# A change to a kernel

A Trainium2 kernel in Tile. Each change is traced through the code before it is run; then its result is given, and at the end why.

## The inputs

From the reference program:

~~~python
D_MODEL = 1024
BATCH = 1
SEQ = 512
DEPTH = 1
PLE_DIM = 256
CHUNK = 128
A_GROUPS = 8
A_GROUP_DIM = D_MODEL // A_GROUPS
A_WIDTH = A_GROUPS * A_GROUP_DIM
B_HEADS = 8
B_QK_DIM = 64
B_V_DIM = 2 * B_QK_DIM
B_QK_WIDTH = B_HEADS * 2 * B_QK_DIM
B_WIDTH = B_HEADS * B_V_DIM
Q_BLOCK = 128
ROPE_THETA = 10000.0
LN_EPS = 1e-5
RMS_EPS = 1e-5
DEEPNORM_ALPHA = (2 * DEPTH) ** 0.25
DEEPNORM_BETA = (8 * DEPTH) ** -0.25
IN_SIZES = (A_WIDTH, A_WIDTH, A_WIDTH, B_QK_WIDTH, B_QK_WIDTH, B_WIDTH, B_WIDTH, D_MODEL, D_MODEL)
IN_WIDTH = sum(IN_SIZES)
IN_OFFSETS = tuple(int(o) for o in np.cumsum(IN_SIZES)[:-1])
B_V_OFFSET = 3 * A_WIDTH + 2 * B_QK_WIDTH
kernel_name = "hybrid_gmlp_diffattn_gated_deepnorm"
_drawn_inputs = setup_inputs
def setup_inputs(seed: int = 0) -> dict:
    key = jax.random.key(seed)
    ks = jax.random.split(key, 24)
    f32 = jnp.float32
    nrm = lambda k, shape, scale: jax.random.normal(k, shape, f32) * scale
    x = nrm(ks[0], (BATCH, SEQ, D_MODEL), 1.0)
    p = nrm(ks[1], (DEPTH, BATCH, SEQ, PLE_DIM), 1.0)
    offset = jax.random.randint(ks[2], (BATCH, 1), 0, 1024, dtype=jnp.int32)
    positions = offset + jnp.arange(SEQ, dtype=jnp.int32)[None, :]
    w_in = nrm(ks[3], (DEPTH, D_MODEL, IN_WIDTH), D_MODEL ** -0.5)
    w_in = w_in.at[:, :, B_V_OFFSET:B_V_OFFSET + B_WIDTH].multiply(DEEPNORM_BETA)
    a_ln_g = 1.0 + nrm(ks[4], (DEPTH, A_WIDTH), 0.05)
    a_ln_b = nrm(ks[5], (DEPTH, A_WIDTH), 0.02)
    a_w_s = nrm(ks[6], (DEPTH, A_GROUPS, CHUNK, CHUNK), CHUNK ** -0.5)
    a_b_s = 1.0 + nrm(ks[7], (DEPTH, A_GROUPS, CHUNK), 0.1)
    b_lam_q1 = nrm(ks[8], (DEPTH, B_QK_DIM), 0.1)
    b_lam_k1 = nrm(ks[9], (DEPTH, B_QK_DIM), 0.1)
    b_lam_q2 = nrm(ks[10], (DEPTH, B_QK_DIM), 0.1)
    b_lam_k2 = nrm(ks[11], (DEPTH, B_QK_DIM), 0.1)
    b_subln_g = 1.0 + nrm(ks[12], (DEPTH, B_V_DIM), 0.05)
    w_branch_a = nrm(ks[13], (DEPTH, A_WIDTH, D_MODEL), A_WIDTH ** -0.5 * DEEPNORM_BETA)
    w_branch_b = nrm(ks[14], (DEPTH, B_WIDTH, D_MODEL), B_WIDTH ** -0.5 * DEEPNORM_BETA)
    w_out = nrm(ks[15], (DEPTH, D_MODEL, D_MODEL), D_MODEL ** -0.5 * DEEPNORM_BETA)
    w_ple = nrm(ks[16], (DEPTH, PLE_DIM, D_MODEL), PLE_DIM ** -0.5 * DEEPNORM_BETA)
    w_ple_gate = nrm(ks[17], (DEPTH, D_MODEL, D_MODEL), D_MODEL ** -0.5)
    ln_g = 1.0 + nrm(ks[18], (DEPTH, D_MODEL), 0.05)
    ln_b = nrm(ks[19], (DEPTH, D_MODEL), 0.02)
    return {"x": x, "p": p, "positions": positions, "w_in": w_in,
            "a_ln_g": a_ln_g, "a_ln_b": a_ln_b, "a_w_s": a_w_s, "a_b_s": a_b_s,
            "b_lam_q1": b_lam_q1, "b_lam_k1": b_lam_k1, "b_lam_q2": b_lam_q2, "b_lam_k2": b_lam_k2,
            "b_subln_g": b_subln_g, "w_branch_a": w_branch_a, "w_branch_b": w_branch_b,
            "w_out": w_out, "w_ple": w_ple, "w_ple_gate": w_ple_gate,
            "ln_g": ln_g, "ln_b": ln_b}
def setup_inputs(seed=0):
    import zlib
    import numpy as np
    out = dict(_drawn_inputs(seed))
    spreads = {}
    factors = {'a_ln_g': 36.242,
     'a_ln_b': 64.0,
     'a_b_s': 8.0,
     'b_lam_q1': 7.441,
     'b_lam_k1': 24.402,
     'b_lam_q2': 38.399,
     'b_lam_k2': 12.436,
     'b_subln_g': 21.502,
     'ln_b': 2.847}
    for name, (base, spread) in spreads.items():
        noise = np.random.default_rng([zlib.crc32(name.encode()), seed]).standard_normal(out[name].shape)
        drawn = base * np.exp(spread * noise) if base else spread * noise
        out[name] = __import__('jax').numpy.asarray(drawn.astype(out[name].dtype))
    for name, factor in factors.items():
        out[name] = (out[name] * factor).astype(out[name].dtype)
    return out
~~~

## The kernel

This version passes the check below.

~~~python
import heapq
import math
from contextlib import ExitStack
import numpy as np
import concourse.bass as bass
import concourse.tile as tile
from concourse import mybir
from concourse._compat import with_exitstack
from concourse.masks import make_identity
F32 = mybir.dt.float32
F32R = mybir.dt.float32r
BF16 = mybir.dt.bfloat16
I32 = mybir.dt.int32
AF = mybir.ActivationFunctionType
OP = mybir.AluOpType
AX = mybir.AxisListType
P = 128
D = 1024
T = 512
KT = D // P
NT = T // P
NH = 8
DK = 64
HALF = DK // 2
PLE = 256
ALPHA = 2.0 ** 0.25
LAM_INIT = 0.2
EPS = 1e-5
BIG = 1e30
WARM = 9
BEGIN = 14
STRETCH = 1.0
PERIOD = (13, 16, 20, 23)
COMBINE = (10, 10, 13, 11)
TURN = (23, 24, 32, 27)
VALUES = (34, 36, 41, 41)
TAIL = (2, 16, 28, 36)
SPATIAL = {3: ((0, 8), (1, 16)), 4: ((2, 8), (3, 16)), 5: ((4, 8), (5, 16)), 6: ((6, 10),), 7: ((7, 10),)}
def two_pi_parts():
    rest, parts = 2.0 * math.pi, []
    for bits in (5, 1, 7, 7):
        e = math.floor(math.log2(rest)) - bits + 1
        q = math.floor(rest / 2.0 ** e) * 2.0 ** e
        parts.append(q)
        rest -= q
    parts.append(float(np.float32(rest)))
    return parts
def feature_units(off, n):
    return [("f", [off + g * P + c for c in range(P)]) for g in range(n)]
def rope_units(off, pair):
    out = []
    for a in range(2):
        cols = []
        for hd in range(2):
            for m in range(2):
                base = off + (2 * pair + hd) * P + m * DK + a * HALF
                cols += list(range(base, base + HALF))
        out.append(("f", cols))
    return out
def token_units(off):
    return [("t", off + c * T, kk) for c in range(2) for kk in range(4)]
UA, VA, ZA, QO, KO, VO, ZB, GA, GB = (i * D for i in range(9))
def plan():
    units = []
    def add(name, w, us):
        units.extend((name, w, u) for u in us)
    v = token_units(VO)
    add("v", "in", v[:4])
    for p in range(4):
        add("k", "in", rope_units(KO, p))
        add("q", "in", rope_units(QO, p))
        if p == 0:
            add("v", "in", v[4:])
        add("zb", "in", feature_units(ZB + 2 * p * P, 2))
    add("ua", "in", feature_units(UA, 8))
    add("va", "in", token_units(VA))
    add("za", "in", feature_units(ZA, 8))
    for d in range(8):
        add("ga", "in", feature_units(GA + d * P, 1))
        add("wa", "a", feature_units(d * P, 1))
    add("ple", "ple", [("p", 0), ("p", 1)])
    add("pg", "pg", token_units(0))
    for d in range(8):
        add("gb", "in", feature_units(GB + d * P, 1))
        add("wb", "b", feature_units(d * P, 1))
    add("out", "out", token_units(0))
    return units
PLAN = plan()
def pack(ws):
    out = np.empty((len(PLAN), P, 1024), np.float32)
    for i, (_, w, u) in enumerate(PLAN):
        a = ws[w]
        if u[0] == "f":
            cols = u[1]
            if cols[-1] - cols[0] == P - 1:
                s = a[:, cols[0]:cols[0] + P]
            else:
                s = a[:, cols]
            out[i] = s.reshape(KT, P, P).transpose(1, 0, 2).reshape(P, 1024)
        elif u[0] == "t":
            _, c, kk = u
            s = a[2 * kk * P:(2 * kk + 2) * P, c:c + T]
            out[i] = s.reshape(2, P, T).transpose(1, 0, 2).reshape(P, 1024)
        else:
            s = a[:, u[1] * T:(u[1] + 1) * T]
            out[i] = s.reshape(2, P, T).transpose(1, 0, 2).reshape(P, 1024)
    return out
def bcast(ap, n, parts=P):
    return bass.AP(tensor=ap.tensor, offset=ap.offset, ap=[[0, parts], [1, n]])
@with_exitstack
def hybrid_layer(ctx: ExitStack, tc: tile.TileContext, a, out: bass.AP):
    nc = tc.nc
    pe, dve, act, pool, sp = nc.tensor, nc.vector, nc.scalar, nc.gpsimd, nc.sync
    ctx.enter_context(tc.manual_schedule())
    consts = ctx.enter_context(tc.tile_pool(name="consts", bufs=1))
    wraw = ctx.enter_context(tc.tile_pool(name="wraw", bufs=3))
    wsp = ctx.enter_context(tc.tile_pool(name="wsp", bufs=4))
    big = ctx.enter_context(tc.tile_pool(name="big", bufs=1))
    psum = ctx.enter_context(tc.tile_pool(name="psum", bufs=1, space=bass.MemoryType.PSUM))
    def pbank(tag, bufs):
        return psum.tile([P, T], F32, tag=tag, name=f"ps_{tag}", bufs=bufs)
    def pp():
        return pbank("pp", 4)
    def other_banks():
        return [pbank("sc", 2), pbank("sc", 2), pbank("tr", 1), pbank("po", 1)]
    clock = [0, 0]
    agenda = []
    def later(n, fn, *args):
        clock[1] += 1
        heapq.heappush(agenda, (clock[0] + n, clock[1], fn, args))
    def product(ps, s, m, start, stop):
        pe.matmul(ps, s, m, start=start, stop=stop)
        clock[0] += 1
        while agenda and agenda[0][0] <= clock[0]:
            _, _, fn, args = heapq.heappop(agenda)
            fn(*args)
    def flush():
        while agenda:
            _, _, fn, args = heapq.heappop(agenda)
            fn(*args)
    def three(ps, s_h, s_l, m_h, m_l, first, last):
        product(ps, s_h, m_h, first, False)
        product(ps, s_h, m_l, False, False)
        product(ps, s_l, m_h, False, last)
    W = a["w"]
    raw, split = {}, {}
    cursor = [0]
    def cut(h, l, x):
        act.activation(h, x, AF.Copy)
        dve.tensor_tensor(out=l, in0=x, in1=h.bitcast(F32), op=OP.subtract)
    def load(u, pieces=1):
        if u < len(PLAN) and u not in raw:
            r = wraw.tile([P, 1024], F32, name="wr", tag="wr")
            n = 1024 // pieces
            raw[u] = r
            for j in range(pieces):
                sp.dma_start(out=r[:, j * n:(j + 1) * n], in_=W[u][:, j * n:(j + 1) * n])
                yield
    def prep(u, pieces=1):
        if u < len(PLAN) and u not in split:
            for _ in load(u):
                pass
            h = wsp.tile([P, 1024], F32R, name="wh", tag="wh")
            l = wsp.tile([P, 1024], F32R, name="wl", tag="wl")
            split[u] = (h, l)
            n = 1024 // pieces
            for j in range(pieces):
                s = slice(j * n, (j + 1) * n)
                cut(h[:, s], l[:, s], raw[u][:, s])
                yield
    def next_unit(name):
        u = cursor[0]
        assert PLAN[u][0] == name, (PLAN[u][0], name)
        cursor[0] += 1
        for g in (prep(u), prep(u + 1), prep(u + 2), prep(u + 3), load(u + 4), load(u + 5)):
            for _ in g:
                pass
        return split.pop(u)
    def feature_group(ps, name, mh, ml):
        h, l = next_unit(name)
        for k in range(KT):
            s = slice(k * P, (k + 1) * P)
            three(ps, h[:, s], l[:, s], mh[:, k, :], ml[:, k, :], k == 0, k == KT - 1)
    def token_chunk(banks, name, sh, sl):
        for k in range(KT):
            if k % 2 == 0:
                h, l = next_unit(name)
            m = slice((k % 2) * T, (k % 2 + 1) * T)
            for t in range(NT):
                ts = slice(t * P, (t + 1) * P)
                three(banks[t], sh[:, k, ts], sl[:, k, ts], h[:, m], l[:, m], k == 0, k == KT - 1)
    def run(gen):
        for _ in gen:
            pass
    zeros = big.tile([P, T], BF16, name="zeros", tag="Y")
    dve.memset(zeros, 0.0)
    idle = pbank("po", 1)
    for _ in range(WARM):
        pe.matmul(idle, zeros[:, :P], zeros, start=True, stop=True)
    xh = big.tile([P, KT, T], F32R, name="xh", tag="X0")
    xl = big.tile([P, KT, T], F32R, name="xl", tag="X1")
    xr = big.tile([P, KT, T], F32, name="xr", tag="U")
    w0, w1, w2 = load(0, 2), load(1), load(2)
    arrive = (w0, w0, None, w1, None, w2, None, None)
    for k in range(KT):
        sp.dma_start(out=xr[:, k, :], in_=a["xT"][k * P:(k + 1) * P, :])
        if arrive[k] is not None:
            next(arrive[k])
    first = prep(0, 2)
    for k in range(KT):
        if k == 2:
            run(prep(1))
        if k == 4:
            run(prep(2))
        cut(xh[:, k, :], xl[:, k, :], xr[:, k, :])
        if k < 2:
            next(first)
    ident = consts.tile([P, P], F32, name="ident")
    make_identity(nc, ident)
    mask = consts.tile([P, T], F32, name="mask")
    pool.memset(mask, 0.0)
    pool.affine_select(out=mask[:, T - P:], in_=mask[:, T - P:], compare_op=OP.is_ge, fill=-BIG,
                       base=0, pattern=[[-1, P]], channel_multiplier=1)
    mhalf = consts.tile([P, 8], F32, name="mhalf")
    pool.memset(mhalf, -0.5)
    halfpi = consts.tile([P, 1], F32, name="halfpi")
    pool.memset(halfpi, math.pi / 2)
    cs = consts.tile([P, T], F32, name="cs")
    sn = consts.tile([P, T], F32, name="sn")
    pool.dma_start(out=sn.bitcast(I32), in_=bcast(a["pos"], T))
    invf = consts.tile([P, 1], F32, name="invf")
    pool.dma_start(out=invf, in_=a["invf"])
    g08 = consts.tile([P, 1], F32, name="g08")
    pool.dma_start(out=g08, in_=a["subln_g"].rearrange("a p -> p a"))
    lamv = consts.tile([P, 4, DK], F32, name="lamv")
    for i, n in enumerate(("q1", "k1", "q2", "k2")):
        pool.dma_start(out=lamv[:, i, :], in_=bcast(a["lam_" + n], DK))
    yb = big.tile([P, NH, T], F32, name="yb", tag="Y")
    attn = ExitStack()
    ap_ = attn.enter_context(tc.tile_pool(name="attn", bufs=1))
    v = ap_.tile([P, NT, D], F32, name="v")
    def small(shape, name, bufs=6):
        return consts.tile(shape, F32, name=name, tag=name, bufs=bufs)
    def rope_tables():
        ang = ap_.tile([P, T], F32, name="ang", tag="m2")
        n = ap_.tile([P, T], F32, name="nn", tag="m3")
        magic = 1.5 * 2.0 ** 23
        near = float(np.float32(2 * math.pi))
        def angles():
            dve.tensor_copy(ang, sn.bitcast(I32))
            dve.tensor_scalar(out=ang, in0=ang, scalar1=invf[:, 0:1], scalar2=None, op0=OP.mult)
        def reduce(parts):
            dve.tensor_scalar(out=n, in0=ang, scalar1=1.0 / (2 * math.pi), scalar2=magic,
                              op0=OP.mult, op1=OP.add)
            dve.tensor_scalar(out=n, in0=n, scalar1=magic, scalar2=None, op0=OP.subtract)
            for c in parts:
                dve.scalar_tensor_tensor(out=ang, in0=n, scalar=-c, in1=ang, op0=OP.mult, op1=OP.add)
        def sines():
            pi32 = float(np.float32(math.pi))
            dve.tensor_scalar(out=ang, in0=ang, scalar1=pi32, scalar2=-pi32, op0=OP.min, op1=OP.max)
            dve.scalar_tensor_tensor(out=n, in0=ang, scalar=-1.0, in1=ang, op0=OP.mult, op1=OP.max)
            act.activation(sn, ang, AF.Sin)
            act.activation(cs, n, AF.Sin, bias=halfpi[:, 0:1], scale=-1.0)
        later(16, angles)
        later(28, reduce, two_pi_parts())
        later(52, reduce, (near, float(np.float32(2 * math.pi - near))))
        later(64, sines)
    neglam = consts.tile([P, 1], F32, name="neglam")
    def lam():
        d = small([P, 2], "lamd", 1)
        e = small([P, 2], "lame", 1)
        junk = small([P, DK], "junk", 1)
        for i in range(2):
            dve.tensor_tensor(out=junk, in0=lamv[:, 2 * i, :], in1=lamv[:, 2 * i + 1, :], op=OP.mult)
            dve.tensor_reduce(out=d[:, i:i + 1], in_=junk, axis=AX.X, op=OP.add)
        act.activation(e, d, AF.Exp)
        dve.tensor_tensor(out=neglam, in0=e[:, 1:2], in1=e[:, 0:1], op=OP.subtract)
        dve.tensor_scalar(out=neglam, in0=neglam, scalar1=-LAM_INIT, scalar2=None, op0=OP.add)
        dve.tensor_scalar(out=g08, in0=g08, scalar1=1.0 - LAM_INIT, scalar2=None, op0=OP.mult)
    def values_of_x(c):
        def out_of(t, bank):
            act.activation(v[:, t, c * T:(c + 1) * T], bank, AF.Copy)
        banks = other_banks()
        token_chunk(banks, "v", xh, xl)
        for t in range(NT):
            later(1 + 3 * t, out_of, t, banks[t])
    stacks = {}
    def rope(name, p):
        A, B = pp(), pp()
        m, parts = [], []
        def turn(bank):
            for table in (cs, sn):
                m.append(ap_.tile([P, T], F32, name=f"m{len(m)}", tag=f"m{len(m)}"))
                dve.tensor_tensor(out=m[-1], in0=bank, in1=table, op=OP.mult)
        def join():
            pool.tensor_tensor(out=m[0], in0=m[0], in1=m[3], op=OP.subtract)
            pool.tensor_tensor(out=m[2], in0=m[2], in1=m[1], op=OP.add)
        def high():
            for j in range(2):
                h = ap_.tile([P, T], F32R, name=f"h{j}", tag=f"h{j}")
                act.activation(h, m[2 * j], AF.Copy)
                parts.append(h)
        def low():
            for j in range(2):
                l = ap_.tile([P, T], F32R, name=f"l{j}", tag=f"l{j}")
                pool.tensor_tensor(out=l, in0=m[2 * j], in1=parts[j].bitcast(F32), op=OP.subtract)
                parts.append(l)
        def stack():
            for hd in range(2):
                s = ap_.tile([P, 2, T], F32R, name=name, tag=name, bufs=3)
                stacks[name, 2 * p + hd] = s
                for b, src in enumerate((parts[0], parts[1], parts[2], parts[3])):
                    for i in range(2):
                        u = 2 * hd + i
                        sp.dma_start(out=s[b * HALF:(b + 1) * HALF, i, :].bitcast(F32),
                                     in_=src[u * HALF:(u + 1) * HALF, :].bitcast(F32))
            if name == "k":
                for hd in range(2):
                    later(10 + 10 * hd, swap, 2 * p + hd)
        def swap(h):
            s = ap_.tile([P, 2, T], F32R, name="kx", tag="kx", bufs=3)
            stacks["kx", h] = s
            k = stacks["k", h]
            for b in range(2):
                sp.dma_start(out=s[b * DK:(b + 1) * DK, :, :].bitcast(F32),
                             in_=k[(1 - b) * DK:(2 - b) * DK, :, :].bitcast(F32))
        feature_group(A, name, xh, xl)
        later(2, turn, A)
        feature_group(B, name, xh, xl)
        later(2, turn, B)
        later(6, join)
        later(14, high)
        later(18, low)
        later(24, stack)
    def gate_b(p):
        def out_of(i, bank):
            act.activation(yb[:, 2 * p + i, :], bank, AF.Silu)
        for i in range(2):
            bank = pp()
            feature_group(bank, "zb", xh, xl)
            later(3 if i else 12, out_of, i, bank)
    def attention(p, begin, stretch=1.0):
        todo = {}
        def scores(h, i):
            n = (i + 1) * P
            N = max(n, 2 * P)
            q, k0, k1 = stacks["q", h], stacks["k", h], stacks["kx", h]
            sc = [pbank("sc", 2) for _ in range(2)]
            for m in range(2):
                for o, kk in enumerate((k0, k1)):
                    pe.matmul(sc[m][:, :N], q[:, m, i * P:(i + 1) * P], kk[:, m, :N],
                              start=o == 0, stop=o == 1)
            pr = [ap_.tile([P, T], F32, name=f"p{m}", tag=f"p{m}", bufs=3) for m in range(2)]
            st = small([P, 4], "st")
            for m in range(2):
                dve.tensor_tensor_reduce(out=pr[m][:, :n], in0=sc[m][:, :n], in1=mask[:, T - n:],
                                         scale=-(DK ** -0.5), scalar=3e38, op0=OP.add, op1=OP.min,
                                         accum_out=st[:, m:m + 1])
                if m == 0:
                    dve.tensor_scalar(out=st[:, 0:1], in0=st[:, 0:1], scalar1=-math.log(T),
                                      scalar2=None, op0=OP.add)
                act.activation(pr[m][:, :n], pr[m][:, :n], AF.Exp, bias=st[:, m:m + 1], scale=-1.0,
                               accum_out=st[:, 2 + m:3 + m])
            todo[h, i] = pr, st
        def combine(h, i):
            n = (i + 1) * P
            pr, st = todo[h, i]
            if i == 0:
                todo["r0", h] = small([P, NT], "r0h", 2)
            r1 = small([P, 1], "r1")
            dve.reciprocal(out=r1, in_=st[:, 3:4])
            rho = small([P, 1], "rho")
            dve.tensor_scalar(out=rho, in0=r1, scalar1=st[:, 2:3], scalar2=neglam[:, 0:1],
                              op0=OP.mult, op1=OP.mult)
            dve.reciprocal(out=todo["r0", h][:, i:i + 1], in_=st[:, 2:3])
            dve.scalar_tensor_tensor(out=pr[0][:, :n], in0=pr[1][:, :n], scalar=rho[:, 0:1],
                                     in1=pr[0][:, :n], op0=OP.mult, op1=OP.add)
            todo[h, i] = pr[0]
        def transposes(h, i):
            n = (i + 1) * P
            ad = todo[h, i]
            tr = pbank("tr", 1)
            for j in range(i + 1):
                pe.transpose(tr[:, j * P:(j + 1) * P], ad[:, j * P:(j + 1) * P], ident)
            at = ap_.tile([P, T], F32, name="at", tag="at", bufs=2)
            act.activation(at[:, :n], tr[:, :n], AF.Copy)
            todo[h, i] = at
        def values(h, i):
            at = todo.pop((h, i))
            if i == 0:
                todo["po", h] = pbank("po", 1)
            po = todo["po", h]
            for j in range(i + 1):
                pe.matmul(po[:, i * P:(i + 1) * P], at[:, j * P:(j + 1) * P],
                          v[:, j, h * P:(h + 1) * P], start=j == 0, stop=j == i)
        def squares(h):
            po = todo.pop(("po", h))
            r0 = todo.pop(("r0", h))
            on = ap_.tile([P, NT, P], F32, name="on", tag="on")
            dve.tensor_tensor(out=on, in0=po.rearrange("p (i d) -> p i d", i=NT),
                              in1=r0[:, :, None].to_broadcast([P, NT, P]), op=OP.mult)
            dve.tensor_scalar(out=on, in0=on, scalar1=2.0 ** 64, scalar2=-2.0 ** 64, op0=OP.min, op1=OP.max)
            sq = ap_.tile([P, NT, P], F32, name="sq", tag="at", bufs=2)
            act.activation(sq, on, AF.Square, scale=2.0 ** -8)
            todo["sq", h] = on, sq
        def norm(h):
            on, sq = todo["sq", h]
            ss = small([P, NT], "ss", 2)
            f = small([P, NT], "f", 2)
            ok = small([P, NT], "ok", 2)
            dve.tensor_reduce(out=ss, in_=sq, axis=AX.X, op=OP.add)
            dve.tensor_scalar(out=ok, in0=ss, scalar1=2.0 ** 112, scalar2=None, op0=OP.is_lt)
            dve.tensor_scalar(out=ss, in0=ss, scalar1=2.0 ** 112, scalar2=2.0 ** 16 / P,
                              op0=OP.min, op1=OP.mult)
            dve.tensor_scalar(out=ss, in0=ss, scalar1=EPS, scalar2=None, op0=OP.add)
            pool.tensor_tensor(out=f, in0=ss, in1=mhalf[:, :NT], op=OP.pow)
            pool.tensor_tensor(out=f, in0=f, in1=ok, op=OP.mult)
            todo["f", h] = f
        def scale(h):
            on, _ = todo["sq", h]
            f = todo.pop(("f", h))
            dve.tensor_tensor(out=on, in0=on, in1=f[:, :, None].to_broadcast([P, NT, P]), op=OP.mult)
        def turned(h):
            on, _ = todo.pop(("sq", h))
            tr = pbank("tr", 1)
            for i in range(NT):
                pe.transpose(tr[:, i * P:(i + 1) * P], on[:, i, :], ident)
            dve.scalar_tensor_tensor(out=yb[:, h, :], in0=tr, scalar=g08[:, 0:1], in1=yb[:, h, :],
                                     op0=OP.mult, op1=OP.mult)
        at = begin
        for hd in range(2):
            h = 2 * p + hd
            for i in range(NT):
                n = round(at)
                later(n, scores, h, i)
                later(n + COMBINE[i], combine, h, i)
                later(n + TURN[i], transposes, h, i)
                later(n + VALUES[i], values, h, i)
                at += PERIOD[i] * stretch
            n += VALUES[NT - 1]
            for d, fn in zip(TAIL, (squares, norm, scale, turned)):
                later(n + d, fn, h)
    rope_tables()
    later(120, lam)
    values_of_x(0)
    for p in range(4):
        if p:
            attention(p - 1, BEGIN)
        rope("k", p)
        rope("q", p)
        if p == 0:
            values_of_x(1)
        gate_b(p)
    attention(3, BEGIN, STRETCH)
    ua = big.tile([P, KT, T], F32, name="ua", tag="U")
    def ua_out(g, bank):
        act.activation(ua[:, g, :], bank, AF.Copy)
    for g in range(KT):
        bank = pp()
        feature_group(bank, "ua", xh, xl)
        later(2, ua_out, g, bank)
    def ua_gelu(g):
        act.activation(ua[:, g, :], ua[:, g, :], AF.Gelu)
    for g in range(KT):
        later(12 + 10 * g, ua_gelu, g)
    va_banks = [pp() for _ in range(NT)]
    token_chunk(va_banks, "va", xh, xl)
    flush()
    attn.close()
    post = ctx.enter_context(tc.tile_pool(name="post", bufs=1))
    va = post.tile([P, NT, D], F32, name="va", tag="V")
    ga_t = post.tile([P, D], F32, name="ga_t", tag="g")
    ba_t = post.tile([P, D], F32, name="ba_t", tag="b")
    aux = post.tile([P, 2, 8, P], F32, name="aux", tag="R")
    wsT, bst = aux[:, 0], aux[:, 1]
    pool.dma_start(out=ga_t, in_=bcast(a["a_ln_g"], D))
    pool.dma_start(out=ba_t, in_=bcast(a["a_ln_b"], D))
    pool.dma_start(out=wsT, in_=a["wsT"])
    pool.dma_start(out=bst.rearrange("p g t -> p (g t)"), in_=bcast(a["a_b_s"], D))
    pool.affine_select(out=wsT, in_=wsT, compare_op=OP.is_ge, fill=0.0, base=0,
                       pattern=[[0, 8], [1, P]], channel_multiplier=-1)
    def tmp(name, bufs=2):
        tag = {"sz": "s", "sg": "s"}.get(name, name)
        return post.tile([P, T], F32, name=name, tag=tag, bufs=bufs)
    def rstd_of(st):
        mv = small([P, 2], "mv")
        dve.bn_aggr(out=mv, in_=st)
        dve.tensor_scalar(out=mv[:, 1:2], in0=mv[:, 1:2], scalar1=EPS, scalar2=None, op0=OP.add)
        rs = small([P, 1], "rs")
        pool.tensor_tensor(out=rs, in0=mv[:, 1:2], in1=mhalf[:, 0:1], op=OP.pow)
        return mv, rs
    vst = [small([P, 2, 6], "vst", 4) for _ in range(NT)]
    def va_gelu(c, t, bank):
        z = va[:, t, c * T:(c + 1) * T]
        act.activation(z, bank, AF.Gelu)
    def va_stats(c, t):
        dve.bn_stats(out=vst[t][:, c, :], in_=va[:, t, c * T:(c + 1) * T])
    def va_norm(t):
        mv, rs = rstd_of(vst[t])
        z = va[:, t, :]
        def centre():
            if t < 2:
                dve.tensor_scalar(out=z, in0=z, scalar1=mv[:, 0:1], scalar2=rs[:, 0:1],
                                  op0=OP.subtract, op1=OP.mult)
                pool.tensor_tensor(out=z, in0=z, in1=ga_t, op=OP.mult)
                pool.tensor_tensor(out=z, in0=z, in1=ba_t, op=OP.add)
            else:
                dve.scalar_tensor_tensor(out=z, in0=z, scalar=mv[:, 0:1], in1=ga_t,
                                         op0=OP.subtract, op1=OP.mult)
                dve.scalar_tensor_tensor(out=z, in0=z, scalar=rs[:, 0:1], in1=ba_t,
                                         op0=OP.mult, op1=OP.add)
        later(7, centre)
    for c in range(2):
        banks = va_banks if c == 0 else other_banks()
        if c == 1:
            token_chunk(banks, "va", xh, xl)
        for t in range(NT):
            later(2 + 4 * t, va_gelu, c, t, banks[t])
            later(6 + 4 * t, va_stats, c, t)
            if c == 1:
                later(7 + 4 * t, va_norm, t)
    yah = post.tile([P, KT, T], F32R, name="yah", tag="P0")
    yal = post.tile([P, KT, T], F32R, name="yal", tag="P1")
    def gate_a(g, bank):
        sz = tmp("sz")
        act.activation(sz, bank, AF.Silu)
        def times():
            dve.tensor_tensor(out=ua[:, g, :], in0=ua[:, g, :], in1=sz, op=OP.mult)
        later(4, times)
    def spatial(g):
        sa = pbank("sc", 2)
        for t in range(NT):
            pe.matmul(sa[:, t * P:(t + 1) * P], va[:, t, g * P:(g + 1) * P], wsT[:, g, :],
                      start=True, stop=True)
        def gated():
            y = tmp("y")
            dve.tensor_tensor(out=y.rearrange("p (n t) -> p n t", n=NT),
                              in0=sa.rearrange("p (n t) -> p n t", n=NT),
                              in1=bst[:, None, g, :].to_broadcast([P, NT, P]), op=OP.add)
            dve.tensor_tensor(out=y, in0=y, in1=ua[:, g, :], op=OP.mult)
            act.activation(yah[:, g, :], y, AF.Copy)
            later(4, low, y)
        def low(y):
            dve.tensor_tensor(out=yal[:, g, :], in0=y, in1=yah[:, g, :].bitcast(F32), op=OP.subtract)
        later(4, gated)
    for g in range(KT):
        bank = pp()
        feature_group(bank, "za", xh, xl)
        later(2, gate_a, g, bank)
        for j, at in SPATIAL.get(g, ()):
            later(at, spatial, j)
    am = big.tile([P, KT, T], F32, name="am", tag="U")
    base = post.tile([P, NT, D], F32, name="base", tag="V")
    sgs = {}
    def am_out(d, bank):
        dve.tensor_tensor(out=am[:, d, :], in0=bank, in1=sgs.pop(d), op=OP.mult)
    def sigmoid(d, bank):
        sgs[d] = tmp("sg")
        act.activation(sgs[d], bank, AF.Sigmoid)
    pts = []
    def load_p():
        for k in range(2):
            pts.append(tmp("xt", 4))
            sp.dma_start(out=pts[k], in_=a["pT"][k * P:(k + 1) * P, :])
    def cut_p():
        for k in range(2):
            cut(phl[:, 0, k, :], phl[:, 1, k, :], pts[k])
    for d in range(KT):
        if d == 4:
            load_p()
        if d == 6:
            phl = post.tile([P, 2, 2, T], F32R, name="phl", tag="R")
            later(4, cut_p)
        bank = pp()
        feature_group(bank, "ga", xh, xl)
        later(2, sigmoid, d, bank)
        bank = pp()
        feature_group(bank, "wa", yah, yal)
        later(2, am_out, d, bank)
    xts = {}
    def load_x(c, t):
        xts[c, t] = tmp("xt", 4)
        sp.dma_start(out=xts[c, t], in_=a["x"][t * P:(t + 1) * P, c * T:(c + 1) * T])
    def base_out(c, t, bank):
        act.activation(base[:, t, c * T:(c + 1) * T], bank, AF.Copy)
    for c in range(2):
        h, l = next_unit("ple")
        for t in range(NT):
            bank = pp()
            ts = slice(t * P, (t + 1) * P)
            for k in range(2):
                m = slice(k * T, (k + 1) * T)
                three(bank, phl[:, 0, k, ts], phl[:, 1, k, ts], h[:, m], l[:, m], k == 0, k == 1)
            later(1, base_out, c, t, bank)
    for t in range(NT):
        load_x(0, t)
    ybh = post.tile([P, KT, T], F32R, name="ybh", tag="P0")
    ybl = post.tile([P, KT, T], F32R, name="ybl", tag="P1")
    def cut_yb(g):
        cut(ybh[:, g, :], ybl[:, g, :], yb[:, g, :])
    def gate_ple(c, t, bank):
        z = base[:, t, c * T:(c + 1) * T]
        sg = tmp("sg")
        act.activation(sg, bank, AF.Sigmoid)
        def add():
            dve.tensor_tensor(out=z, in0=z, in1=sg, op=OP.mult)
            dve.scalar_tensor_tensor(out=z, in0=xts.pop((c, t)), scalar=ALPHA, in1=z,
                                     op0=OP.mult, op1=OP.add)
            if c == 0:
                load_x(1, t)
        later(4, add)
    for g in range(KT):
        later(12 + 10 * g, cut_yb, g)
    for c in range(2):
        banks = [pp() for _ in range(NT)] if c == 0 else other_banks()
        token_chunk(banks, "pg", xh, xl)
        for t in range(NT):
            later(2 + 5 * t, gate_ple, c, t, banks[t])
    mh = post.tile([P, KT, T], F32R, name="mh", tag="R")
    ml = big.tile([P, KT, T], F32R, name="ml", tag="Y")
    lg = post.tile([P, D], F32, name="lg", tag="g")
    lb = post.tile([P, D], F32, name="lb", tag="b")
    pool.dma_start(out=lg, in_=bcast(a["ln_g"], D))
    pool.dma_start(out=lb, in_=bcast(a["ln_b"], D))
    def merge(d, sg, bank):
        m = tmp("y")
        dve.tensor_tensor(out=m, in0=bank, in1=sg, op=OP.mult)
        dve.tensor_tensor(out=m, in0=m, in1=am[:, d, :], op=OP.add)
        act.activation(mh[:, d, :], m, AF.Copy)
        later(4, low_m, d, m)
    def low_m(d, m):
        dve.tensor_tensor(out=ml[:, d, :], in0=m, in1=mh[:, d, :].bitcast(F32), op=OP.subtract)
    for d in range(KT):
        bank = pp()
        feature_group(bank, "gb", xh, xl)
        later(2, sigmoid, d, bank)
        bank = pp()
        feature_group(bank, "wb", ybh, ybl)
        later(2, lambda d, bank: merge(d, sgs.pop(d), bank), d, bank)
    zst = [small([P, 2 if t < NT - 1 else 3, 6], "vst", 4) for t in range(NT)]
    def residual(t, piece, n, bank):
        z = base[:, t, piece * n:(piece + 1) * n]
        dve.tensor_tensor(out=z, in0=bank, in1=z, op=OP.add)
        dve.bn_stats(out=zst[t][:, piece if n == T else piece - 1, :], in_=z)
    def last_norm(t, cuts):
        mv, rs = rstd_of(zst[t])
        if t == 0:
            z, nb = base[:, t, :], small([P, 1], "nb", 1)
            dve.scalar_tensor_tensor(out=nb, in0=mv[:, 0:1], scalar=-1.0, in1=rs, op0=OP.mult, op1=OP.mult)
            act.activation(z, z, AF.Identity, bias=nb[:, 0:1], scale=rs[:, 0:1])
            pool.tensor_tensor(out=z, in0=z, in1=lg, op=OP.mult)
            def shift():
                pool.tensor_tensor(out=z, in0=z, in1=lb, op=OP.add)
                sp.dma_start(out=out[t * P:(t + 1) * P, :], in_=z)
            later(26, shift)
            return
        for c in cuts:
            z = base[:, t, c]
            dve.scalar_tensor_tensor(out=z, in0=z, scalar=mv[:, 0:1], in1=lg[:, c],
                                     op0=OP.subtract, op1=OP.mult)
        for c in cuts:
            z = base[:, t, c]
            dve.scalar_tensor_tensor(out=z, in0=z, scalar=rs[:, 0:1], in1=lb[:, c], op0=OP.mult, op1=OP.add)
            sp.dma_start(out=out[t * P:(t + 1) * P, c], in_=z)
    banks = other_banks()
    token_chunk(banks, "out", mh, ml)
    for t in range(NT):
        later(2 + 6 * t, residual, t, 0, T, banks[t])
    units = []
    for t in range(NT):
        ts = slice(t * P, (t + 1) * P)
        n = T if t < NT - 1 else T // 2
        for j in range(T // n):
            bank = pp()
            for k in range(KT):
                if len(units) <= k // 2:
                    units.append(next_unit("out"))
                h, l = units[k // 2]
                m = slice((k % 2) * T + j * n, (k % 2) * T + (j + 1) * n)
                three(bank[:, :n], mh[:, k, ts], ml[:, k, ts], h[:, m], l[:, m], k == 0, k == KT - 1)
            later(1, residual, t, T // n + j, n, bank[:, :n])
        later(1, last_norm, t, [slice(0, D)] if t < NT - 1 else [slice(0, T), slice(T, D)])
    flush()
def kernel(**inputs):
    import concourse.bacc as _bacc
    from concourse.bass_utils import run_bass_kernel_spmd as _run
    i = {k: np.asarray(v) for k, v in inputs.items()}
    inv_freq = np.power(10000.0, -np.arange(0, DK, 2) / DK).astype(np.float32)
    host = {
        "w": pack({"in": i["w_in"][0], "a": i["w_branch_a"][0], "b": i["w_branch_b"][0],
                   "out": i["w_out"][0], "ple": i["w_ple"][0], "pg": i["w_ple_gate"][0]}),
        "x": i["x"][0],
        "xT": i["x"][0].T,
        "pT": i["p"][0, 0].T,
        "pos": i["positions"],
        "invf": np.tile(inv_freq, 4)[:, None],
        "a_ln_g": i["a_ln_g"],
        "a_ln_b": i["a_ln_b"],
        "wsT": i["a_w_s"][0].transpose(2, 0, 1),
        "a_b_s": i["a_b_s"][0].reshape(1, D),
        "lam_q1": i["b_lam_q1"],
        "lam_k1": i["b_lam_k1"],
        "lam_q2": i["b_lam_q2"],
        "lam_k2": i["b_lam_k2"],
        "subln_g": i["b_subln_g"],
        "ln_g": i["ln_g"],
        "ln_b": i["ln_b"],
    }
    nc = _bacc.Bacc("TRN2", target_bir_lowering=False, num_devices=1)
    arrays, args = {}, {}
    for name, v in host.items():
        arr = np.ascontiguousarray(v)
        arrays[f"in_{name}"] = arr
        args[name] = nc.dram_tensor(f"in_{name}", arr.shape, mybir.dt.from_np(arr.dtype),
                                    kind="ExternalInput").ap()
    out = nc.dram_tensor("out_0", (T, D), F32, kind="ExternalOutput").ap()
    with tile.TileContext(nc) as tc:
        hybrid_layer(tc, args, out)
    r = _run(nc, [arrays], core_ids=[0])
    return r.results[0]["out_0"].reshape(1, T, D)
~~~

## The check

Each version is built for the chip and then run in the instruction-level simulator with its race detector on. The run must end, and the outputs must be finite and agree with the reference within bounds. A version can fail by a data race, a semaphore race, a deadlock, NaN or inf, wrong values, a read of memory that it has not written, or a refusal by the build. The simulator fills memory that was never written with NaN and refuses most reads of bytes that still belong to an earlier tile. Tile gives a tile its slot at its first write; tiles of one tag take their slots in the order in which the code first writes them, while other ready work may be reordered; a deadlock over slots is found when the kernel is built.

## Change 1, to the kernel above

~~~diff
--- before.py
+++ after.py
@@ -242,8 +242,8 @@
     def small(shape, name, bufs=6):
         return consts.tile(shape, F32, name=name, tag=name, bufs=bufs)
     def rope_tables():
-        ang = ap_.tile([P, T], F32, name="ang", tag="m2")
-        n = ap_.tile([P, T], F32, name="nn", tag="m3")
+        ang = ap_.tile([P, T], F32, name="ang", tag="m2", bufs=2)
+        n = ap_.tile([P, T], F32, name="nn", tag="m3", bufs=2)
         magic = 1.5 * 2.0 ** 23
         near = float(np.float32(2 * math.pi))
         def angles():
@@ -290,7 +290,8 @@
         m, parts = [], []
         def turn(bank):
             for table in (cs, sn):
-                m.append(ap_.tile([P, T], F32, name=f"m{len(m)}", tag=f"m{len(m)}"))
+                m.append(ap_.tile([P, T], F32, name=f"m{len(m)}", tag=f"m{len(m)}",
+                                 bufs=2))
                 dve.tensor_tensor(out=m[-1], in0=bank, in1=table, op=OP.mult)
         def join():
             pool.tensor_tensor(out=m[0], in0=m[0], in1=m[3], op=OP.subtract)
@@ -419,7 +420,7 @@
         def scale(h):
             on, _ = todo["sq", h]
             f = todo.pop(("f", h))
-            dve.tensor_tensor(out=on, in0=on, in1=f[:, :, None].to_broadcast([P, NT, P]), op=OP.mult)
+            pool.tensor_tensor(out=on, in0=on, in1=f[:, :, None].to_broadcast([P, NT, P]), op=OP.mult)
         def turned(h):
             on, _ = todo.pop(("sq", h))
             tr = pbank("tr", 1)
~~~

### Trace

1. Hunks in order.
   - `rope_tables`: `ang` (tag `m2`) and `n` (tag `m3`), both [128, 512] F32, get `bufs=2`.
   - `turn` in `rope`: tags `m0` to `m3` of the pool `attn` get `bufs=2`.
   - `scale`: the multiply of `on` [128, 4, 128] by `f` moves from the Vector engine to GpSimd.

2. Hunk 1, consistency of tags. `ang` and `n` share `m2` and `m3` with the rope tiles, and every declaration of those two tags now says 2. `m0` and `m1` are declared only in `turn`. No tag carries two different counts.

3. Hunk 2, slot order. On the first trip, "k" of p = 0, `m2` is first written by `angles` at 16 products and by the second `turn` after that. The code draws `ang` in slot 0 and the first rope tile in slot 1. The next trip, "q", needs slot 0, whose tile `ang` was last read in `sines` (`act.activation(sn, ang, AF.Sin)`). That is issued at 64 products, well before the first `turn`, since `values_of_x(0)` issues 192 products beforehand. A middle trip (p = 2) reuses the slot of two ropes earlier, whose last readers are `high` and `low` of that rope. The last trip (p = 3, "q") is alike. An extra slot only loosens the wait, and Tile places it. No cycle arises.

4. Hunk 2, space. Each m tile is 512 × 4 = 2048 B per partition. The four tags go from 8192 to 16384 B, so `attn` grows by 8192 B. Does it still fit? A sum is needed.
   - `attn`: `v` 4·1024·4 = 16384; m tags 16384; `h0`, `h1`, `l0`, `l1` 8192; `k`, `q`, `kx` 3 slots each of 2·512·4 = 4096, so 36864; `p0`, `p1` 2·3·2048 = 12288; `at` 2·2048 = 4096 (with `sq`); `on` 2048. Total 96256.
   - `big`: X0, X1, U and Y at 16384 each, 65536.
   - `wsp`: `wh` and `wl`, 4 slots each of 4096, 32768.
   - `wraw`: 3·4096 = 12288.
   - `consts`: `ident` 512, `mask`, `cs`, `sn` 6144, `lamv` 1024, and five small ones at 32 each after padding, 7840 in all. The `small` tags come to 32+32+256 for lambda, 192 for `st`, 64 for `r0h`, 384 for `r1` and `rho`, 192 for `ss`, `f`, `ok`, 384 for `mv` and `rs`, 384 for `vst`, 32 for `nb`: 1952. Total 9792.

5. Sum while `attn` is open: 96256 + 65536 + 32768 + 12288 + 9792 = 216640 B, or 211.6 KiB. The Trainium skill's SBUF page gives 224 KiB active per partition less 16 KiB of DMA-descriptor scratch, about 208 KiB = 212992 B. The sum is 3648 B over.

6. Could the count be too high? The later `consts` tags (`mv`, `rs`, `vst`, `nb`) are 800 B; without them 215840 B remain, still 2848 B over. Dropping all small-tile padding saves at most about 1 KiB more, which leaves it over. `big` cannot shrink: X0 and X1 hold x, Y holds `yb` from `gate_b(0)`, and U holds `xr` and later `ua`, whose first write precedes `attn.close()`. The pool `attn` is closed only after `flush()`, so `post` does not overlap it.

7. Against the old version: 216640 − 8192 = 208448 B, under 212992, consistent with its passing. The `post` phase: V 16384, g and b 8192, R 16384, P0 and P1 32768, s, y and xt 16384, total 90112; with the rest 210496 B, also under. So the passing code's peak was in `post` with 2496 B to spare, and the new `attn` peak outgrows it by 6144 B.

8. Hunk 3. `on` and `f` both lie in SBUF, so GpSimd may touch them; no PSUM operand appears. `f` was written by GpSimd in `norm`, on the same partitions, and Tile supplies the dependency to it and to the `pe.transpose` in `turned`. The op is a plain F32 multiply with a zero-step source, legal as a read. Nothing fails here.

9. Weighing. The slot order and the engine move hold. The space overrun does not depend on any schedule and comes before any run: the allocation of the SBUF pools is expected to fail at build. The remaining doubt is the exact usable limit, since the overrun is only a few KiB beyond an approximate 208 KiB.

Verdict before the run: the build refuses it (chance of passing: 10 in 100).

### Result

The version was refused by the build.

~~~text
ValueError: Not enough space for pool "attn" with 94 kb per partition, max_allocated=0 in MemoryType.SB. There was 90.28125 kb per partition left
  Pool allocated at kernel.py:240
  line 719, in kernel: hybrid_layer(tc, args, out)
~~~

## Trying a fix

Steps 4 and 5 found this fault. Their 96256 B for `attn` is the message's 94 kb; the 90.28125 kb left is 92448 B, so the pool is 3808 B over. A repair must free two 2048 B slots; `m1` and `m3` are last read in `join`, so their second slots go.

~~~diff
--- before.py
+++ after.py
@@ -244,5 +244,5 @@
     def rope_tables():
         ang = ap_.tile([P, T], F32, name="ang", tag="m2", bufs=2)
-        n = ap_.tile([P, T], F32, name="nn", tag="m3", bufs=2)
+        n = ap_.tile([P, T], F32, name="nn", tag="m3")
         magic = 1.5 * 2.0 ** 23
         near = float(np.float32(2 * math.pi))
@@ -292,5 +292,5 @@
             for table in (cs, sn):
                 m.append(ap_.tile([P, T], F32, name=f"m{len(m)}", tag=f"m{len(m)}",
-                                 bufs=2))
+                                 bufs=2 - len(m) % 2))
                 dve.tensor_tensor(out=m[-1], in0=bank, in1=table, op=OP.mult)
         def join():
~~~

`m0` and `m2`, which live until `low`, keep two slots; `m1` and `m3` return to one, as in the passing kernel. `attn` falls to 92160 B, or 90 kb, under 90.28125 kb by 288 B. The later pool `post` needs 88 kb, unchanged. `ang` agrees with `m2` and `nn` with `m3` on their counts. The margin is thin but rests on the message's own figures. The multiply moved to `pool` has not yet run; its operands are in SBUF and Tile orders it, so little risk remains. Chance of passing: 93 in 100.

The patched version passed the check.

The run confirms that the `attn` pool and the pools after it fit, and that `scale` on `pool` is correct in the check; the patched version was not run on a chip. The patch cures the shortage. It gives up the second slots of `m1` and `m3`, so a later rope's products of those two tags wait for `join`. "must free two 2048 B slots" is too narrow: one 4096 B slot of `k`, `q` or `kx` would also cover 3808 B.

## Why change 1 failed

The slots of all pools open together must fit in one partition; the Trainium skill's SBUF page gives the limit, 224 KiB less 16 KiB of DMA-descriptor scratch. `bufs` multiplies the size of every tag it touches. Before the change each of `m0` to `m3` had one slot, so `attn` took 88064 B, less than the 90112 B of the later `post`, which fits in the same remainder.

On a chip. The build refuses this version, so no program exists and nothing reaches a chip.

The trace in hindsight. The verdict before the run was right. Steps 4 to 6 decided it.

Step 3 is false in "`values_of_x(0)` issues 192 products": 8 × 4 × 3 = 96, still after 64. Its "last readers are `high` and `low`" holds for `m0` and `m2`; `m1` and `m3` are last read in `join`.

Step 5's "3648 B over" is 3808 by the message, and step 7's "2496 B to spare" is 2336 against the same remainder. The 160 B gap, which step 6's "2848 B over" shares, is not explained by printed lines; the three steps rest on an approximate 208 KiB. The result settles step 9's doubt about that limit. The patched version passed with `scale` still on `pool`, as step 8 expected.

To carry over. When a change raises `bufs` on a tag, multiply it out for every tag it touches and add up all SBUF pools open at that moment, in bytes, against the usable partition size, because a few KiB can decide the build.
